# A change to a kernel

A Trainium2 kernel in raw Bass. Each change is traced through the code before it is run; then its result is given, and at the end why.

## The inputs

From the reference program:

~~~python
D_MODEL = 2048
BATCH = 1
SEQ = 256
DEPTH = 1
CHUNK = 64
SB_HEADS = 8
SB_HEAD_DIM = 128
SB_WIDTH = SB_HEADS * SB_HEAD_DIM
SB_QBLOCK = 128
HG_HEADS = 8
HG_KEY_DIM = 128
HG_VAL_DIM = 128
HG_WIDTH = HG_HEADS * HG_KEY_DIM
HG_VWIDTH = HG_HEADS * HG_VAL_DIM
RMS_EPS = 1e-6
PEER_HEADS = 8
PEER_HALF = 128
PEER_QDIM = 2 * PEER_HALF
N_KEYS = 128
N_EXPERTS = N_KEYS * N_KEYS
PEER_TOPK = 16
PEER_TOKBLOCK = 128
DEEPNORM_ALPHA = (2.0 * DEPTH) ** 0.25
DEEPNORM_BETA = (8.0 * DEPTH) ** -0.25
LN_EPS = 1e-5
IN_SIZES = (SB_WIDTH, SB_WIDTH, SB_WIDTH,
            HG_WIDTH, HG_WIDTH, HG_VWIDTH, HG_VWIDTH,
            D_MODEL, D_MODEL)
IN_OFFSETS = tuple(int(v) for v in np.cumsum(IN_SIZES)[:-1])
D_IN = int(sum(IN_SIZES))
kernel_name = "hybrid_sb_hgrn2_peer_deepnorm_block"
_drawn_inputs = setup_inputs
def setup_inputs(seed: int = 0) -> dict:
    key = jax.random.key(seed)
    ks = jax.random.split(key, 20)
    def nrm(k, shape, scale):
        return jax.random.normal(k, shape, jnp.float32) * scale
    L = DEPTH
    return {
        "x": nrm(ks[0], (BATCH, SEQ, D_MODEL), 1.0),
        "c": nrm(ks[1], (BATCH, D_MODEL), 1.0),
        "w_ada": nrm(ks[2], (L, D_MODEL, 6 * D_MODEL), 0.5 * D_MODEL ** -0.5),
        "b_ada": nrm(ks[3], (L, 6 * D_MODEL), 0.01),
        "w_in": nrm(ks[4], (L, D_MODEL, D_IN), D_MODEL ** -0.5),
        "hg_lb_logits": nrm(ks[5], (DEPTH + 1, HG_WIDTH), 0.1),
        "hg_norm_g": 1.0 + nrm(ks[6], (L, HG_VWIDTH), 0.02),
        "w_branch_a": nrm(ks[7], (L, SB_WIDTH, D_MODEL), SB_WIDTH ** -0.5),
        "w_branch_b": nrm(ks[8], (L, HG_VWIDTH, D_MODEL), HG_VWIDTH ** -0.5),
        "w_out": nrm(ks[9], (L, D_MODEL, D_MODEL), DEEPNORM_BETA * D_MODEL ** -0.5),
        "ln1_g": 1.0 + nrm(ks[10], (L, D_MODEL), 0.02),
        "ln1_b": nrm(ks[11], (L, D_MODEL), 0.02),
        "peer_wq": nrm(ks[12], (L, D_MODEL, PEER_HEADS * PEER_QDIM), D_MODEL ** -0.5),
        "peer_subkeys": nrm(ks[13], (L, PEER_HEADS, 2, N_KEYS, PEER_HALF), PEER_HALF ** -0.5),
        "peer_u": nrm(ks[14], (L, N_EXPERTS, D_MODEL), D_MODEL ** -0.5),
        "peer_v": nrm(ks[15], (L, N_EXPERTS, D_MODEL), DEEPNORM_BETA),
        "ln2_g": 1.0 + nrm(ks[16], (L, D_MODEL), 0.02),
        "ln2_b": nrm(ks[17], (L, D_MODEL), 0.02),
    }
def setup_inputs(seed=0):
    import zlib
    import numpy as np
    out = dict(_drawn_inputs(seed))
    spreads = {}
    factors = {'hg_norm_g': 3.181, 'ln2_g': 2.899, 'ln2_b': 2.826}
    for name, (base, spread) in spreads.items():
        noise = np.random.default_rng([zlib.crc32(name.encode()), seed]).standard_normal(out[name].shape)
        drawn = base * np.exp(spread * noise) if base else spread * noise
        out[name] = __import__('jax').numpy.asarray(drawn.astype(out[name].dtype))
    for name, factor in factors.items():
        out[name] = (out[name] * factor).astype(out[name].dtype)
    return out
~~~

## The kernel

This version passes the check below. Parts that the changes do not touch are left out, as marked.

~~~python
import itertools
import math
from contextlib import ExitStack, contextmanager
import numpy as np
import concourse.bass as bass
from concourse import mybir
F32 = mybir.dt.float32
U32 = mybir.dt.uint32
ALU = mybir.AluOpType
ACT = mybir.ActivationFunctionType
AX_X = mybir.AxisListType.X
ds = bass.ds
P = 128
TOKENS = 256
BLOCKS = TOKENS // P
D_MODEL = 2048
KT = D_MODEL // P
HEADS = 8
HEAD_DIM = 128
COLS = 256
PAIRS = HEADS * HEAD_DIM // COLS
CHUNK = KT * COLS
# ... lines 23 to 25 left out
TOPK = 16
SLOTS = HEADS * TOPK
N_KEYS = 128
# ... lines 29 to 35 left out
QUADS = 4
GROUP = P // QUADS
QCOLS = D_MODEL // QUADS
# ... lines 39 to 41 left out
Z_SCALE = 1.0 / math.sqrt(HEAD_DIM)
LOWEST = -3.0e38
EARLY_PAIRS = 3
# ... lines 45 to 53 stand in the diff
GATE0 = HGRN0 + 4 * PAIRS
GATES = D_MODEL // COLS
OUT0 = GATE0 + 3 * GATES
QUERY0 = OUT0 + D_MODEL // COLS
N_CHUNKS = QUERY0 + D_MODEL // COLS
C_IDENT = 0
C_ONES = C_IDENT + P
C_LATER = C_ONES + P
# ... lines 62 to 74 left out
    before = c[:, C_BEFORE:C_LEVELS].reshape(P, 3, P)
# ... lines 76 to 88 left out
class Steps:
    def __init__(self, engine, sem):
        self.engine, self.sem, self.base, self.n = engine, sem, 0, 0
    def step(self, instruction):
        instruction.then_inc(self.sem, 1)
        self.n += 1
    def settle(self):
        self.engine.wait_ge(*self.reached())
    def reached(self):
        return self.sem, self.base + self.n
    def link(self, instruction):
        self.step(instruction)
        self.settle()
    @contextmanager
    def loop(self, count, steps):
        before = self.base + self.n
# ... lines 105 to 109 left out
def block_kernel(nc, consts, x_rows, x_t, cond_cols, ada_early, ada_late, bias_cols, bias_late, w_early, weights, lb_logits, norm_gain,
                 ln_cols, ln_rows, subkeys_t, expert_u, expert_v, dense_u, x_mid, mod2, out):
    with ExitStack() as ctx:
        def sb(name, shape, dt=F32):
            return ctx.enter_context(nc.sbuf_tensor(name, shape, dt))
        def sem(name):
            return ctx.enter_context(nc.semaphore(name))
# ... lines 117 to 120 left out
        arena = sb("arena", [P, 7 * CHUNK])
        ring = [arena[:, s * CHUNK:(s + 1) * CHUNK].rearrange("p (k n) -> p k n", k=KT) for s in range(4)]
# ... lines 123 to 126 left out
        h2_t = arena[:, 6 * CHUNK:7 * CHUNK].rearrange("p (k t) -> p k t", k=KT)
# ... lines 128 to 130 left out
        xr = buf_a[:].rearrange("p (b n) -> p b n", b=BLOCKS)
# ... lines 132 to 135 left out
        h2 = buf_b[:].rearrange("p (b n) -> p b n", b=BLOCKS)
# ... lines 137 to 139 left out
        gate1, shift2, scale2 = (mod_rows[:, n * D_MODEL:(n + 1) * D_MODEL] for n in range(3))
        gate2q = mod_rows[:, 3 * D_MODEL:3 * D_MODEL + QCOLS]
        row = D_MODEL
        u_slot = [arena[:, s * row:(s + 1) * row] for s in (4, 5, 6, 7)] + [shift2]
# ... lines 144 to 152 left out
        ident, ones = cst[:, C_IDENT:C_ONES], cst[:, C_ONES:C_LATER]
        later = cst[:, C_LATER:C_BEFORE]
        before = cst[:, C_BEFORE:C_LEVELS]
# ... lines 156 to 169 left out
        gain2_col, bias2_col = cols[:, 194:210], cols[:, 210:226]
# ... lines 171 to 210 left out
        sk = part(2048).rearrange("p (c n) -> p c n", c=2 * HEADS)
        pq_t = [part(512) for _ in range(2)]
# ... lines 213 to 224 left out
        pos = sb("pos", [P, TOPK], U32)
        hilo = sb("hilo", [P, 2, TOPK], U32)
# ... lines 227 to 233 stand in the diff
        gates_q = part(BLOCKS * SLOTS).rearrange("p (b s) -> p b s", b=BLOCKS)
# ... lines 235 to 241 stand in the diff
        s_bias = sem("late_bias_loaded")
        loaded = [sem(f"slot{s}_loaded") for s in range(4)]
        used = [sem1(f"slot{s}_used") for s in range(4)]
# ... lines 245 to 259 left out
        s_on, s_tr, s_bt = sem("o_normed"), sem("o_transposed"), sem1("hgrn_ready")
        s_ea, s_eb, s_a, s_am, s_bm = sem1("ga_exp"), sem1("gb_exp"), sem("branch_a"), sem1("a_merged"), sem1("b_merged")
# ... lines 262 to 274 stand in the diff
        dense_used = [sem1(f"dense{s}_used") for s in range(2)]
        s_dact, s_tok, s_slot = sem("dense_act_ready"), sem("choice_transposed"), sem("choice_by_slot")
# ... lines 277 to 285 left out
        def wait_alone(engine, sem, value):
            engine.wait_ge(sem, value)
            engine.nop(nofuse=True)
        def wait_for_row(engine, row):
            engine.wait_ge(u_used[row % U_RING], 2 + row // U_RING)
        F_ATTN = (4, 4, 4, 4)
        F_HGRN = tuple(n + m * 2 for n, m in zip(F_ATTN, (1, 1, 1, 0)))
        F_GATE = tuple(n + PAIRS for n in F_HGRN)
        F_OUT = tuple(n + m * GATES for n, m in zip(F_GATE, (1, 1, 1, 0)))
        F_QUERY = tuple(n + 2 for n in F_OUT)
        F_END = tuple(n + m * 4 for n, m in zip(F_QUERY, (1, 1, 0, 0)))
# ... lines 297 to 303 stand in the diff
        def shares(steps, count):
            return {step: range(i * count // len(steps), (i + 1) * count // len(steps)) for i, step in enumerate(steps)}
        BEFORE_MASKS = 20
        DENSE_U_AT = shares(dense_steps[0], 4 * BEFORE_MASKS)
        for step, pieces in shares(dense_steps[1], 4 * (DENSE - BEFORE_MASKS)).items():
            DENSE_U_AT[step] = [4 * BEFORE_MASKS + i for i in pieces]
        DENSE_V_AT = shares(v_steps, 4 * DENSE)
        TOKENS_AT = shares(mask_steps, TOKENS)
        SOFT_AT = {choice_steps[4 * k - 2]: k for k in range(4, BLOCKS * HEADS)}
        BATCHES_OF_HEADS = [(0, 0, 1), (0, 1, 4), (0, 4, HEADS), (1, 0, HEADS)]
# ... lines 314 to 317 left out
        for step, pieces in DENSE_U_AT.items():
# ... lines 319 to 323 left out
        for step in row_order[:row_order.index((HEADS, TOPK - 1)) + 1]:
            if step in mask_steps and mask_steps.index(step) >= MIX_DELAY and mask_steps.index(step) % 4 == MIX_DELAY % 4:
                WEIGH_AT[step] = mixed
                DONE_TILES[mixed] = done
                mixed += 1
            for a in GELU_AT.get(step, ()):
                MIXED_AT.setdefault(step, []).append(a)
                DONE_TOKENS[a] = mixed * BATCH
# ... lines 332 to 337 stand in the diff
            sp.dma_start(cols[:, 128:160], bias_cols).then_inc(s_cols, 16)
            sp.dma_start(logits, lb_logits).then_inc(s_cols, 16)
            sp.dma_start(norm_col, norm_gain).then_inc(s_cols, 16)
            sp.dma_start(cols[:, 162:194], ln_cols).then_inc(s_cols, 16)
            for g in range(EARLY_STEPS):
                for a in range(2):
                    n = 2 * g + a
                    s = n % 4
                    sp.wait_ge(used[s], 1 + n // 4)
                    sp.dma_start(arena[:, s * CHUNK:(s + 1) * CHUNK], ada_early[n * P:(n + 1) * P, :]).then_inc(loaded[s], 16)
                sp.wait_ge(early_used[g % 2], 1 + g // 2)
                sp.dma_start(early_slot[g % 2].rearrange("p k n -> p (k n)"), w_early[g * P:(g + 1) * P, :])\
                    .then_inc(early_loaded[g % 2], 16)
                if g == 0:
                    sp.dma_start(buf_a[:], x_t).then_inc(s_x, 16)
            sp.dma_start(cst[:], consts).then_inc(s_const, 16)
            def stream(turns, first, slots, filled):
                with sp.Fori(0, turns) as i:
                    for s in slots:
                        sp.wait_ge(used[s], i + (1 + filled[s]))
                        sp.dma_start(arena[:, s * CHUNK:(s + 1) * CHUNK],
                                     weights[ds((i * len(slots) + first + s) * P, P), :]).then_inc(loaded[s], 16)
            stream(2, ATTN0, range(3), F_ATTN)
            stream(PAIRS, HGRN0, range(4), F_HGRN)
            stream(GATES, GATE0, range(3), F_GATE)
            sp.wait_ge(used[1], 1 + F_OUT[1])
            sp.dma_start(xr, x_rows).then_inc(s_xr, 16)
            stream(2, OUT0, range(4), F_OUT)
            sp.wait_ge(s_mg, 1 + GATES)
            sp.dma_start(sk, subkeys_t).then_inc(s_sk, 16)
            sp.wait_ge(s_row, 1 + 12)
# ... lines 369 to 375 stand in the diff
                sp.wait_ge(dense_used[a % 2], 1 + a // 2)
                sp.dma_start(dense_slot[a % 2], dense_u[a * P:(a + 1) * P, :]).then_inc(dense_loaded[a % 2], 16)
            def load_v_tile(a):
                t = DENSE + a
                sp.wait_ge(dense_used[t % 2], 1 + t // 2)
# ... lines 381 to 387 stand in the diff
                sp.dma_start(ln2q[j * GROUP:(j + 1) * GROUP], ln_rows[2:4, j * QCOLS:(j + 1) * QCOLS].partition_broadcast(GROUP))\
                    .then_inc(s_ln[1], 16)
            for a in range(2, DENSE):
                load_v_tile(a)
            for a in range(BLOCKS * QUADS):
                sp.wait_ge(s_fin, a + 1)
                for j in range(QUADS):
                    sp.dma_start(out[a * GROUP:(a + 1) * GROUP, j * QCOLS:(j + 1) * QCOLS],
                                 xo[j * GROUP:(j + 1) * GROUP, a // QUADS, a % QUADS]).then_inc(s_out, 16)
            sp.wait_ge(s_out, 16 * BLOCKS * QUADS * QUADS)
        @block.gpsimd
        def _(pool):
# ... lines 400 to 407 left out
            for g in range(2):
                with pool.Fori(0, KT // 2) as i:
                    for s in range(2):
                        pool.wait_ge(ada_used[s], i + (1 + g * KT // 2))
                        pool.dma_start(ada_slot[s], ada_late[ds((i * 2 + s) * P, P), g * ADA_COLS:(g + 1) * ADA_COLS])\
                            .then_inc(ada_loaded[s], 16)
            for s in range(2):
                pool.wait_ge(ada_used[s], 1 + KT)
            pool.dma_start(ln1, ln_rows[0:2, :].partition_broadcast(P)).then_inc(s_ln[0], 16)
            def gather_row(table, indices, n, e, slots, row_used, row_loaded):
                row = n * TOPK + e
                ring = len(slots)
                wait_alone(pool, row_used[row % ring], 1 + row // ring)
                column = n % HEADS * TOPK + e
                pool.indirect_dma_start(slots[row % ring], None, table,
                                        bass.IndirectOffsetOnAxis(ap=indices[:, n // HEADS, column:column + 1], axis=0),
                                        bounds_check=GATHERED - 1, oob_is_err=False)\
                    .then_inc(row_loaded[row % ring], 16)
            def gather_u(n, e):
# ... lines 427 to 444 stand in the diff
            for n in range(1, BLOCKS * HEADS):
                wait_alone(pool, s_ex, n + 1)
                for e in range(TOPK):
                    gather_u(n, e)
                    if e == 0 and n in (2, 5, HEADS + 1):
                        wait_alone(pool, s_exq, (2, 5, HEADS + 1).index(n) + 2)
# ... lines 451 to 457 left out
        def _(act_e):
# ... lines 459 to 461 left out
            run(cond_sig, cond_in, ACT.Exp, scale=-1.0).then_inc(s_sig, 1)
# ... lines 463 to 466 left out
            for g in range(EARLY_STEPS):
# ... lines 468 to 472 left out
                for k in range(2 * g, 2 * g + 2):
                    run(h_t[:, k], h_t[:, k], ACT.Identity, bias=shift1[:, k:k + 1], scale=scale1[:, k:k + 1]).then_inc(s_h, 1)
            def q_copy(pair, bank):
                run(qk_t[:, pair, 0], ps[:, bank, :].rearrange("p (h t) -> p h t", h=2), ACT.Copy, scale=Z_SCALE).then_inc(s_q, 1)
            def v_copy(pair):
                act_e.wait_ge(used[V_SLOTS[pair]], 1 + F_ATTN[V_SLOTS[pair]] + V_TURNS[pair] + 1)
                run(v_rows, ps[:, V_BANKS[pair], :].rearrange("p (b n) -> p b n", b=2), ACT.Copy).then_inc(s_v, 1)
# ... lines 480 to 483 left out
            for pair in range(PAIRS):
# ... lines 485 to 487 left out
                run(a_log, a_exp, ACT.Ln, bias=1.0).then_inc(s_log, 1)
# ... lines 489 to 492 left out
                if pair == EARLY_PAIRS - 1:
                    act_e.wait_ge(used[0], 1 + F_ATTN[0] + 2)
# ... lines 495 to 497 left out
            with me.loop(PAIRS, 5) as i:
                act_e.wait_ge(used[0], i + (1 + F_HGRN[0] + 1))
                act_e.wait_ge(s_bt, 1 + i)
                run(f_gate, ps[:, 0, :], ACT.Exp, scale=-1.0).then_inc(s_ef, 1)
                act_e.wait_ge(s_f, i * 2 + 2)
                run(f_log, f_gate, ACT.Ln).then_inc(s_lf, 1)
                act_e.wait_ge(used[1], i + (1 + F_HGRN[1] + 1))
                run(hq_t, ps[:, 1, :], ACT.Copy).then_inc(s_hq, 1)
# ... lines 506 to 508 left out
                act_e.wait_ge(used[2], i + (1 + F_HGRN[2] + 1))
                run(hv_rows, ps[:, 2, :].rearrange("p (b n) -> p b n", b=2), ACT.Copy).then_inc(s_hv, 1)
                act_e.wait_ge(s_cr, i + 1)
                run(cross_t, ps[:, 2, 0:256].rearrange("p (h t) -> p h t", h=2), ACT.Copy).then_inc(s_crr, 1)
# ... lines 513 to 518 left out
                run(rstd, rstd, ACT.Exp, scale=-0.5).then_inc(s_rs, 1)
                act_e.wait_ge(used[3], i + (1 + F_HGRN[3] + 1))
                run(g_exp, ps[:, 7, :], ACT.Exp, scale=-1.0).then_inc(s_eg, 1)
            with me.loop(GATES, 0) as i:
                act_e.wait_ge(used[0], i + (1 + F_GATE[0] + 1))
                act_e.wait_ge(s_am, 1 + i)
                run(ga_exp, ps[:, 0, :], ACT.Exp, scale=-1.0).then_inc(s_ea, 1)
                act_e.wait_ge(used[1], i + (1 + F_GATE[1] + 1))
                act_e.wait_ge(s_bm, 1 + i)
                run(gb_exp, ps[:, 1, :], ACT.Exp, scale=-1.0).then_inc(s_eb, 1)
            for n in range(12):
                act_e.wait_ge(s_mm, n + 1)
                run(mod_rows[:, n * 512:(n + 1) * 512], ps[:, 5 + n % 2, :], ACT.Copy).then_inc(s_row, 1)
            act_e.wait_ge(s_mm, 13)
            run(gate2q, ps[:, 5, :], ACT.Identity, bias=1.0).then_inc(s_row, 1)
            nc.scalar.preload_act_table_set("natural_log_exp_and_others")
            for b in range(BLOCKS):
                act_e.wait_ge(s_var, b + 1)
                me.link(run(ln_log[b], ln_mv[b][:, 1:2], ACT.Ln))
                run(ln_rstd[b], ln_log[b], ACT.Exp, scale=-0.5).then_inc(s_std, 1)
            act_e.wait_ge(s_std, BLOCKS)
            me.link(run(ln_log[1], ln_mv[1][:, 0:1], ACT.Copy, scale=-1.0))
# ... lines 541 to 552 stand in the diff
                run(own, own, ACT.Exp).then_inc(s_se, 1)
            def gelu(n):
                wait_for_row(act_e, (n + 1) * TOPK - 1)
                if n:
                    act_e.wait_ge(s_wgt, n)
                to_quads(lambda k, g: gel_q[k * GROUP:(k + 1) * GROUP, g * QUADS:(g + 1) * QUADS],
                         lambda k, g: act[n % 2][g * GROUP:(g + 1) * GROUP, k * QUADS:(k + 1) * QUADS], ACT.Gelu).then_inc(s_gel, 1)
            def to_quads(target, source, function):
# ... lines 561 to 566 left out
            def batch_to_quads(target, source, i):
                b, first, end = BATCHES_OF_HEADS[i]
# ... lines 569 to 572 left out
            def experts_to_quads(i):
                b, _, end = BATCHES_OF_HEADS[i]
                act_e.wait_ge(s_ex, b * HEADS + end)
                batch_to_quads(expert_q, expert, i).then_inc(s_exq, 1)
            def gates_to_quads(i):
                b, _, end = BATCHES_OF_HEADS[i]
                act_e.wait_ge(s_gl, b * HEADS + end)
                batch_to_quads(gates_q, gates_left, i).then_inc(s_gq, 1)
            def rstd_of_groups(turn, first, last):
                act_e.wait_ge(s_moment, turn + 1)
                me.link(run(q_log[:, first:last], q_mv[:, first:last, 1], ACT.Ln, bias=ln_eps))
                run(q_rstd[:, first:last], q_log[:, first:last], ACT.Exp, scale=-0.5).then_inc(s_std, 1)
# ... lines 585 to 599 left out
            def choice_by_slot(b):
# ... lines 601 to 606 left out
                run(minus_gate_t[:, t], ps[:, 6, 2 * P:3 * P], ACT.Copy, scale=-1.0).then_inc(s_slot, 1)
            def mask_cols(t):
# ... lines 609 to 611 left out
                me.link(run(distance[t // 2 % 2], keys, ACT.Abs, bias=minus_col_t[:, t:t + 1]))
                run(col_mask[:, t % MASKS], distance[t // 2 % 2], ACT.Relu, bias=gate_t[:, t:t + 1], scale=minus_gate_t[:, t:t + 1])\
                    .then_inc(s_col, 1)
            def keep(h, b, halves):
                s = h % 2
# ... lines 617 to 634 stand in the diff
                    act_e.wait_ge(used[s], 1 + F_QUERY[s] + h // 2 + 1)
# ... lines 636 to 643 stand in the diff
                if h == 0:
                    soft_exp(0)
                if h == 1:
                    experts_to_quads(0)
                if h == 3:
# ... lines 649 to 654 stand in the diff
                    soft_exp(3)
            for n in range(1, BLOCKS * HEADS):
# ... lines 657 to 682 left out
        def _(pe):
            mm = nc.tensor.matmul
# ... lines 685 to 697 left out
            for g in range(EARLY_STEPS):
                pe.wait_ge(used[(2 * g + 1) % 4], 2 + (2 * g + 1) // 4)
# ... lines 700 to 703 left out
                for k in range(2):
                    pe.wait_ge(s_h, 2 * g + k + 1)
                    for c in range(EARLY_TILES):
                        first, end = g == 0 and k == 0, g == EARLY_STEPS - 1 and k == 1
# ... lines 708 to 771 left out
            with pe.Fori(0, PAIRS) as i:
# ... lines 773 to 806 left out
                project_t(7, 3, h_t, halves=[1]).then_inc(used[3], 1)
# ... lines 808 to 812 left out
            with pe.Fori(0, GATES) as i:
                pe.wait_ge(loaded[0], i * 16 + (F_GATE[0] + 1) * 16)
                pe.wait_ge(s_ea, 1 + i)
                project_t(0, 0, h_t).then_inc(used[0], 1)
                pe.wait_ge(loaded[1], i * 16 + (F_GATE[1] + 1) * 16)
                pe.wait_ge(s_eb, 1 + i)
                project_t(1, 1, h_t).then_inc(used[1], 1)
                pe.wait_ge(loaded[2], i * 16 + (F_GATE[2] + 1) * 16)
# ... lines 821 to 823 left out
                project_t(3, 2, hgrn_t, BRANCH_KT, BRANCH_KT).then_inc(used[2], 1)
            def spread_mod_rows(which):
                for n in which:
                    if n > 1:
                        pe.wait_ge(s_row, n)
# ... lines 829 to 834 left out
                    mm(ps[:, 5 + n % 2, :], ones, mod_rows[:, n * 512:(n + 1) * 512], start=True, stop=True).then_inc(s_mm, 1)
            for s in range(2):
                pe.wait_ge(ada_used[s], 1 + KT)
            spread_mod_rows(range(4))
            pe.wait_ge(s_mg, 1 + GATES)
            for i in range(2):
                for s in range(4):
                    pe.wait_ge(loaded[s], (F_OUT[s] + i + 1) * 16)
                    if i:
                        pe.wait_ge(s_y, 2 + s)
                    project_rows(s, s, merged_t).then_inc(used[s], 1)
                    if (i, s) == (1, 0):
                        pe.wait_ge(s_modl, 16)
# ... lines 848 to 869 stand in the diff
                pe.wait_ge(v_loaded[row % V_RING], 16 * (row // V_RING + 1))
                for j in range(QUADS):
                    last = mm(ps[j * GROUP:(j + 1) * GROUP, n // HEADS * QUADS + g, :], spread_w[n % 2][:, e, :],
                              v_slot[row % V_RING][:, j * QCOLS:(j + 1) * QCOLS],
                              start=n % HEADS == 0 and e % QUADS == 0, stop=False, skip_group_check=True)
                last.then_inc(v_used[row % V_RING], 1)
            def turn_stats(turn, groups):
                pe.wait_ge(s_stat, turn + 1)
# ... lines 878 to 904 left out
            def transpose_choice(b):
# ... lines 906 to 909 left out
                nc.tensor.transpose(ps[:, 6, 2 * P:3 * P], gates[:, b, :], ident).then_inc(s_tok, 1)
            def spread_gates(t):
# ... lines 912 to 920 left out
                mm(ps[:, 6 + i % 2, t % BATCH * DENSE:(t % BATCH + 1) * DENSE], col_mask[:, t % MASKS], row_mask[i % 2][:, t % BATCH, :],
                   start=True, stop=True, skip_group_check=True).then_inc(s_gmm, 1)
            def score_half(h, c):
                s = h % 2
                for b in range(BLOCKS):
# ... lines 926 to 960 stand in the diff
                if n == FIRST_MASKS:
                    pe.wait_ge(s_gt, BLOCKS * HEADS)
# ... lines 963 to 981 left out
        def _(dve):
# ... lines 983 to 999 left out
            v.tensor_scalar(scale1_bias, scale1_bias, 1.0, None, ALU.add).then_inc(s_modc, 1)
            for g in range(EARLY_STEPS):
# ... lines 1002 to 1004 left out
                for a in range(2):
# ... lines 1006 to 1009 left out
                    for r in range(KT // 2):
# ... lines 1011 to 1013 left out
                        else:
                            row = v.scalar_tensor_tensor(out=total, in0=tile[:, r], scalar=factor, in1=total, op0=ALU.mult, op1=ALU.add)
# ... lines 1016 to 1048 left out
            with me.loop(PAIRS, 9) as i:
# ... lines 1050 to 1063 left out
                for h in range(2):
                    end = cum[:, h, 0, P - 1:P]
                    v.tensor_scalar(far[:, h, 0], cum[:, h, 0], -1.0, end, ALU.mult, ALU.add)
                    v.tensor_copy(far[:, h, 1], cum[:, h, 1])
                for n in range(LEVELS):
# ... lines 1069 to 1071 left out
                    end = c[:, :, 0, half - 1:half].to_broadcast([P, 256 // half, half])
# ... lines 1073 to 1116 left out
            with me.loop(GATES, 4) as i:
# ... lines 1118 to 1128 left out
                dve.wait_ge(used[2], i + (1 + F_GATE[2] + 1))
# ... lines 1130 to 1132 left out
                v.tensor_tensor(merged_t[:, ds(i * 2, 2), :], m_a.rearrange("p (h t) -> p h t", h=2),
                                m_b.rearrange("p (h t) -> p h t", h=2), ALU.add).then_inc(s_mg, 1)
            def gain_and_bias():
# ... lines 1136 to 1139 left out
                v.tensor_tensor(bias2_col, shifts, bias2_col, ALU.add).then_inc(s_colp, 1)
            dve.wait_ge(s_xr, 16)
            dve.wait_ge(s_row, 1 + 4)
            y = out_term
            for i in range(2):
                for s in range(4):
                    dve.wait_ge(used[s], i + (1 + F_OUT[s] + 1))
# ... lines 1147 to 1156 left out
                    if s % 2:
                        dve.wait_ge(s_y, i * 4 + (2 + s))
                        for b in range(BLOCKS):
                            me.step(v.bn_stats(ln_stats[b][:, i * 2 + s // 2:i * 2 + s // 2 + 1].rearrange("p a c -> p (a c)"),
                                               xr[:, b, (i * 4 + (s - 1)) * COLS:(i * 4 + (s + 1)) * COLS]))
            me.settle()
            def mean_and_variance(b):
                me.link(v.bn_aggr(ln_mv[b], ln_stats[b].rearrange("p a c -> p (a c)")))
                v.tensor_scalar(ln_mv[b][:, 1:2], ln_mv[b][:, 1:2], LN_EPS, None, ALU.add).then_inc(s_var, 1)
            for b in range(BLOCKS):
                mean_and_variance(b)
# ... lines 1168 to 1191 stand in the diff
                for value, scores in zip(values, source):
                    me.step(v.max(value[:, 0:8], scores))
                wait_alone(dve, *me.reached())
            def strike(values, indices, source, reduced):
                for j in range(len(source)):
                    me.step(v.max_index(indices[j][:, 0:8], values[j][:, 0:8], source[j]))
                    me.step(v.match_replace(reduced[j], values[j][:, 0:8], source[j], LOWEST))
                wait_alone(dve, *me.reached())
            def next8(values, indices, reduced):
                for value, left in zip(values, reduced):
                    me.step(v.max(value[:, 8:16], left))
                wait_alone(dve, *me.reached())
                for j in range(len(reduced)):
                    me.step(v.max_index(indices[j][:, 8:16], values[j][:, 8:16], reduced[j]))
                me.settle()
            def choice(k):
                b, h = k // HEADS, k % HEADS
                own = slice(h * TOPK, (h + 1) * TOPK)
# ... lines 1210 to 1220 stand in the diff
                wait_alone(dve, *me.reached())
                pairs, pairs_left = [cand.rearrange("p a c -> p (a c)")], [onehot[:, 0:256]]
                best8([best], pairs)
                strike([best], [pos[:]], pairs, pairs_left)
                yield
                next8([best], [pos[:]], pairs_left)
                v.tensor_scalar(gates[:, b, own], best, best[:, 0:1], None, ALU.subtract).then_inc(s_sd, 1)
                me.step(v.tensor_scalar(hilo[:, 0], pos[:], 4, None, ALU.logical_shift_right))
# ... lines 1229 to 1241 left out
            def normed_gates(k):
                b, h = k // HEADS, k % HEADS
                own = slice(h * TOPK, (h + 1) * TOPK)
                dve.wait_ge(s_se, k + 1)
                me.link(v.tensor_reduce(soft_sum, gates[:, b, own], AX_X, ALU.add))
# ... lines 1247 to 1249 left out
                v.scalar_tensor_tensor(out=gates_left[:, b, own], in0=halves_of[:, 0, b, own], scalar=float(FIRST_DENSE),
                                       in1=gates[:, b, own], op0=ALU.is_lt, op1=ALU.mult).then_inc(s_gl, 1)
# ... lines 1252 to 1263 stand in the diff
                dve.wait_ge(s_gel, n + 1)
                dve.wait_ge(s_gq, 1 + next(i for i, (c, first, end) in enumerate(BATCHES_OF_HEADS) if c == b and first <= h < end))
# ... lines 1266 to 1269 left out
                v.tensor_tensor(spread_w[n % 2], same_token.unsqueeze(1).to_broadcast([P, TOPK, GROUP]),
                                wgt_q.unsqueeze(2).to_broadcast([P, TOPK, GROUP]), ALU.mult).then_inc(s_wgt, 1)
                dve.wait_ge(s_wgt, n + 1)
            def add_to_rows(turn, groups):
                dve.wait_ge(s_xq, 16)
# ... lines 1275 to 1288 left out
            def moments(turn, groups):
                dve.wait_ge(s_turned, turn + 1)
# ... lines 1291 to 1295 left out
            def finish_group(turn, a):
                rows = xo[:, a // QUADS, a % QUADS]
                dve.wait_ge(s_ln[1], 16 * QUADS)
                dve.wait_ge(s_moment, turn + 1)
                me.link(v.scalar_tensor_tensor(out=rows, in0=rows, scalar=q_mv[:, a, 0:1], in1=ln2q[:, 0], op0=ALU.subtract, op1=ALU.mult))
                dve.wait_ge(s_std, BLOCKS + turn + 1)
# ... lines 1302 to 1352 left out
                    dve.wait_ge(s_dw, done // BATCH)
                    v.tensor_tensor(own, own, raw_act[a % 2][:, 0:done], ALU.mult).then_inc(s_raw, 1)
# ... lines 1355 to 1363 stand in the diff
                    reduce_row(n, e)
                    if n == 1 and e == 0:
                        weigh(0)
                    if (n, e) in choice_steps:
# ... lines 1368 to 1370 left out
                    if (n, e) in mask_steps:
                        step = mask_steps.index((n, e))
# ... lines 1373 to 1396 left out
def kernel(x, c, w_ada, b_ada, w_in, hg_lb_logits, hg_norm_g, w_branch_a, w_branch_b, w_out,
# ... lines 1398 to 1415 left out
    weights = np.concatenate([attention, woven(hg_f, hg_q, hg_i, hg_g), woven(gate_a, gate_b, branches),
# ... lines 1417 to 1442 left out
    x_mid = nc.dram_tensor("x_mid", (P, BLOCKS * D_MODEL), F32, kind="Internal").ap()
# ... lines 1444 to 1447 left out
~~~

## The check

Each version is built for the chip and then run in the instruction-level simulator with its race detector on. The run must end, and the outputs must be finite and agree with the reference within bounds. A version can fail by a data race, a semaphore race, a deadlock, NaN or inf, wrong values, a read of memory that it has not written, or a refusal by the build. The simulator fills memory that was never written with NaN and refuses most reads of bytes that still belong to an earlier tile. The race detector takes semaphore waits and drains, with what follows from them, as order. Queue order serves between TensorE's matmuls and transposes, except in the row-tile case below; on another engine it does not order a compute instruction's write after an earlier compute instruction's read, whatever the distance. It also counts as data races, when nothing orders them, two engines on one PSUM bank and 32-partition quadrant, reads included; two matmuls from different row tiles of one tiling mode into one bank and quadrant; and two Pool instructions in which different Q7 cores both read or both write the same 16 partitions, the cores being counted from each operand's start partition. A wait on an engine's compute instruction covers its earlier compute instructions. Most reads of SBUF or PSUM bytes last written under another tensor's name are refused, padding included.

## Change 1, to the kernel above

~~~diff
--- before.py
+++ after.py
@@ -45,9 +45,8 @@
 EARLY_TILES = EARLY_PAIRS * 2 * COLS // P
 EARLY_STEPS = KT // 2
 MOD_COLS = 4 * P
-TRANSPOSED_BANKS = (0, 1, 2, 3, 4, 7, 5, 0)
-BY_VECTOR = (0, 1, 3, 5)
-BY_SCALAR = (2, 4, 6, 7)
+TURNED = 4
+QUERY_ORDER = tuple(4 * (2 * i + c) + k for i in range(2) for k in range(4) for c in range(2))
 V_BANKS, V_SLOTS, V_TURNS = (7, 2, 2, 2), (0, 1, 2, 2), (0, 0, 0, 1)
 ATTN0 = 0
 HGRN0 = ATTN0 + PAIRS + 2
@@ -227,7 +226,7 @@
         expert = sb("expert", [P, BLOCKS, SLOTS], U32)
         mod2_rows = rest[0:2 * KT, 0, :]
         first_source = pq_t[1][:, 0:256].rearrange("p (c n) -> p c n", c=2)
-        late = pq_t[0][:, 0:256].rearrange("p (c n) -> p c n", c=2)
+        first_query = pq_t[1][:, 256:512]
         act = [part(TOPK) for _ in range(2)]
         gel_q, wgt_q = part(TOPK), part(TOPK)
         gates_left = part(BLOCKS * SLOTS).rearrange("p (b s) -> p b s", b=BLOCKS)
@@ -235,7 +234,7 @@
         col_t = part(TOKENS)
         distance = [pq_t[1][:, n * N_KEYS:(n + 1) * N_KEYS] for n in range(2)]
         raw_act = [pq_t[0][:, n * TOKENS:(n + 1) * TOKENS] for n in range(2)]
-        products = [xr[:, 1], sk.rearrange("p c n -> p (c n)")]
+        products = [h2[:, 1], xr[:, 1], xr[:, 1]] + [sk.rearrange("p c n -> p (c n)")] * (BLOCKS * HEADS - 3)
         expert_q = sb("expert_q", [P, BLOCKS, SLOTS], U32)
         ps = ctx.enter_context(nc.psum_tensor("ps", [P, 8, 512], F32))
         s_const, s_x, s_cols = sem("const_loaded"), sem("x_loaded"), sem("cols_loaded")
@@ -262,13 +261,14 @@
         s_mm, s_row, s_mg = sem("mod_row_products"), sem1("mod_rows_ready"), sem1("merged_ready")
         s_xr, s_ln, s_sk = sem("x_rows_loaded"), [sem("ln1_loaded"), sem("ln2_loaded")], sem("subkeys_loaded")
         s_modst, s_modl, s_mcol, s_colp = sem("mod_row_stored"), sem("mod_rows_loaded"), sem("mod2_cols_turned"), sem("norm_cols_ready")
-        s_x1, s_mid, s_xq = sem("x_mid_ready"), sem("x_mid_stored"), sem("x_quads_loaded")
+        s_x1, s_mid, s_xq = sem("x_mid_ready"), [sem("x_mid0_stored"), sem("x_mid1_stored")], sem("x_quads_loaded")
         s_stat, s_turned, s_moment = sem("quad_stats_ready"), sem("quad_stats_turned"), sem("row_moments_ready")
         s_y, s_var, s_std, s_xn, s_fin = sem1("out_added"), sem("ln_var"), sem("ln_rstd"), [sem("x_normed0"), sem("x_normed1")], sem("rows_final")
-        s_h2, s_h2p = sem("h2_ready"), sem("x_transposed")
+        s_h2, s_h2p, s_h2r = sem("h2_rows_ready"), sem("x_transposed"), sem("h2_turned_back")
         s_h2v, s_h2a = sem("h2t_by_vector"), sem("h2t_by_scalar")
         s_pq, s_ks, s_kept = sem("pq_ready"), sem("key_scores"), sem("scores_kept")
-        s_half, s_pq_half, s_ks_half, s_first = sem("query_half"), sem("pq_half_ready"), sem("key_scores_half"), sem("first_scores_kept")
+        s_q0, s_q0r, s_q0t, s_pq0 = sem("first_query"), sem("first_query_rows"), sem("first_query_turned"), sem("first_pq_ready")
+        s_ks0, s_first = sem("first_key_scores"), sem("first_scores_kept")
         s_sd, s_se, s_ex, s_gt = sem("soft_in"), sem("soft_exp"), sem("experts_ready"), sem("gates_ready")
         s_exq, s_gq, s_gl = sem("experts_in_quads"), sem("gates_in_quads"), sem("gathered_gates_ready")
         dense_loaded = [sem(f"dense{s}_loaded") for s in range(2)]
@@ -297,7 +297,7 @@
         FIRST_MASKS = 5
         FIRST_BESIDE = 8
         row_order = [(n, e) for n in range(BLOCKS * HEADS) for e in range(TOPK)]
-        choice_steps = row_order[1:TOPK // 2:2] + [row_order[TOPK + i * 64 // 56] for i in range(56)]
+        choice_steps = row_order[4:12:2] + [row_order[TOPK + i * 64 // 56] for i in range(56)]
         dense_steps = [row_order[TOPK + FIRST_BESIDE + 1:5 * TOPK], row_order[5 * TOPK:9 * TOPK - 4]]
         mask_steps = [(n, e) for n in range(FIRST_MASKS, HEADS + 1) for e in range(TOPK)]
         v_steps = [(n, e) for n in range(HEADS + 2, HEADS + 6) for e in range(TOPK)]
@@ -332,6 +332,10 @@
                 done += 1
         DONE_TILES[mixed] = done
         assert done == DENSE and mixed == BATCHES - 1, (done, mixed)
+        def store_residual(engine, b):
+            for g in range(QUADS):
+                engine.dma_start(x_mid.rearrange("(j t) (a c) -> a t j c", t=GROUP, c=QCOLS)[b * QUADS + g],
+                                 xr[g * GROUP:(g + 1) * GROUP, b].rearrange("t (j c) -> t j c", j=QUADS)).then_inc(s_mid[b], 16)
         @block.sync
         def _(sp):
             sp.dma_start(cols[:, 0:16], cond_cols).then_inc(s_cols, 16)
@@ -369,7 +373,13 @@
             sp.dma_start(mod2, mod_rows[0:1, D_MODEL:3 * D_MODEL]).then_inc(s_modst, 16)
             sp.wait_ge(s_modst, 16)
             sp.dma_start(mod2_rows, mod2.rearrange("o (j p) -> (o j) p", p=P)).then_inc(s_modl, 16)
-            stream(4, QUERY0, range(2), F_QUERY)
+            for c in range(HEADS):
+                s = c % 2
+                sp.wait_ge(used[s], 1 + F_QUERY[s] + c // 2)
+                sp.dma_start(arena[:, s * CHUNK:(s + 1) * CHUNK], weights[(QUERY0 + c) * P:(QUERY0 + c + 1) * P, :]).then_inc(loaded[s], 16)
+                if c == 2:
+                    sp.wait_ge(s_x1, 2)
+                    store_residual(sp, 1)
             for s in range(2):
                 sp.wait_ge(used[s], 1 + F_END[s])
             for a in range(DENSE):
@@ -381,7 +391,8 @@
                 sp.dma_start(dense_slot[t % 2], expert_v[GATHERED + a * P:GATHERED + (a + 1) * P, :]).then_inc(dense_loaded[t % 2], 16)
             for a in range(2):
                 load_v_tile(a)
-            sp.wait_ge(s_mid, 16 * BLOCKS * QUADS)
+            for b in range(BLOCKS):
+                sp.wait_ge(s_mid[b], 16 * QUADS)
             sp.dma_start(xq.rearrange("p b g c -> p (b g c)"), x_mid).then_inc(s_xq, 16)
             sp.wait_ge(s_gmm, TOKENS)
             for j in range(QUADS):
@@ -427,18 +438,16 @@
                 gather_row(expert_u, expert, n, e, u_slot, u_used, u_loaded)
             def gather_v(n, e):
                 gather_row(expert_v, expert_q, n, e, v_slot, v_used, v_loaded)
-            for b in range(BLOCKS):
-                pool.wait_ge(s_x1, b + 1)
-                for g in range(QUADS):
-                    pool.dma_start(x_mid.rearrange("(j t) (a c) -> a t j c", t=GROUP, c=QCOLS)[b * QUADS + g],
-                                   xr[g * GROUP:(g + 1) * GROUP, b].rearrange("t (j c) -> t j c", j=QUADS)).then_inc(s_mid, 16)
+            pool.wait_ge(s_x1, 1)
+            store_residual(pool, 0)
             wait_alone(pool, s_ex, 1)
             for e in range(TOPK):
                 if e == U_RING - 1:
-                    wait_alone(pool, s_h2, BLOCKS)
+                    wait_alone(pool, s_modst, 16)
                 gather_u(0, e)
                 early = e - (TOPK - 2 * V_RING + 1)
                 if early == 0:
+                    wait_alone(pool, s_x1, 2)
                     wait_alone(pool, s_exq, 1)
                 if early >= 0 and early % 2 == 0:
                     gather_v(0, early // 2)
@@ -541,12 +550,13 @@
             me.link(run(ln_log[1], ln_log[1], ACT.Copy, scale=ln_rstd[1]))
             run(xr[:, 1], xr[:, 1], ACT.Identity, bias=ln_log[1], scale=ln_rstd[1]).then_inc(s_xn[1], 1)
             act_e.wait_ge(s_colp, 1)
-            for j in BY_SCALAR:
-                act_e.wait_ge(s_h2p, j + 1)
-                for k in (2 * j, 2 * j + 1):
-                    last = run(h2_t[:, k], ps[:, TRANSPOSED_BANKS[j], k % 2 * TOKENS:(k % 2 + 1) * TOKENS], ACT.Identity,
-                               bias=bias2_col[:, k:k + 1], scale=gain2_col[:, k:k + 1])
-                last.then_inc(s_h2a, 1)
+            def h2_cols_by_scalar(b):
+                for g in (1, 3):
+                    act_e.wait_ge(s_h2p, b * TURNED + g + 1)
+                    for k in range(4 * g, 4 * g + 4):
+                        run(h2_t[:, k, b * P:(b + 1) * P], ps[:, g, k % 4 * P:(k % 4 + 1) * P], ACT.Identity,
+                            bias=bias2_col[:, k:k + 1], scale=gain2_col[:, k:k + 1]).then_inc(s_h2a, 1)
+            h2_cols_by_scalar(0)
             def soft_exp(k):
                 own = gates[:, k // HEADS, k % HEADS * TOPK:(k % HEADS + 1) * TOPK]
                 act_e.wait_ge(s_sd, k + 1)
@@ -617,18 +627,28 @@
                 return run(kept_scores[b][:, 2 * h + halves.start:2 * h + halves.stop, :],
                            ps[:, 4 + b, (2 * s + halves.start) * N_KEYS:(2 * s + halves.stop) * N_KEYS].rearrange("p (c n) -> p c n", n=N_KEYS),
                            ACT.Copy)
-            def first_scores():
-                act_e.wait_ge(s_half, 1)
-                run(pq_t[0][:, 0:TOKENS], ps[:, 6, 0:TOKENS], ACT.Copy).then_inc(s_pq_half, 1)
-                act_e.wait_ge(s_ks_half, 1)
-                run(first_source[:, 0, :], ps[:, 4, 0:N_KEYS], ACT.Copy).then_inc(s_first, 1)
-                me.step(keep(0, 1, slice(0, 1)))
-                act_e.wait_ge(used[0], 1 + F_QUERY[0] + 1)
-                run(pq_t[0][:, TOKENS:2 * TOKENS], ps[:, 7, TOKENS:2 * TOKENS], ACT.Copy).then_inc(s_pq, 1)
-                act_e.wait_ge(s_ks, 1)
-                run(first_source[:, 1, :], ps[:, 4, N_KEYS:2 * N_KEYS], ACT.Copy).then_inc(s_first, 1)
-                keep(0, 1, slice(1, 2)).then_inc(s_kept, 1)
-            first_scores()
+            def h2_rows(b, groups):
+                for g in groups:
+                    act_e.wait_ge(s_h2r, b * TURNED + g + 1)
+                    run(h2[:, b, g * 512:(g + 1) * 512], ps[:, g, :], ACT.Copy).then_inc(s_h2, 1)
+            def first_query_rows(b):
+                act_e.wait_ge(s_q0, b + 1)
+                run(first_query, ps[:, 6 + b, 0:2 * P], ACT.Copy).then_inc(s_q0r, 1)
+            def first_pq(b):
+                act_e.wait_ge(s_q0t, b + 1)
+                return run(pq_t[0].rearrange("p (c t) -> p c t", c=2)[:, :, b * P:(b + 1) * P],
+                           ps[:, 6 + b, 2 * P:4 * P].rearrange("p (c t) -> p c t", c=2), ACT.Copy)
+            first_query_rows(0)
+            first_pq(0).then_inc(s_pq0, 1)
+            act_e.wait_ge(s_ks0, 1)
+            run(first_source, ps[:, 4, 0:2 * N_KEYS].rearrange("p (c n) -> p c n", c=2), ACT.Copy).then_inc(s_first, 1)
+            h2_cols_by_scalar(1)
+            first_query_rows(1)
+            h2_rows(0, (0, 1))
+            first_pq(1).then_inc(s_pq, 1)
+            h2_rows(0, (2, 3))
+            act_e.wait_ge(s_ks, 1)
+            keep(0, 1, slice(0, 2)).then_inc(s_kept, 1)
             for h in range(HEADS):
                 s = h % 2
                 if h:
@@ -636,8 +656,7 @@
                     run(pq_t[s], ps[:, 6 + s, :], ACT.Copy).then_inc(s_pq, 1)
                     act_e.wait_ge(s_ks, h + 1)
                     if h == 1:
-                        act_e.wait_ge(s_h2, 1)
-                        act_e.wait_ge(s_mid, 16 * BLOCKS * QUADS)
+                        act_e.wait_ge(s_mid[0], 16 * QUADS)
                     for b in range(BLOCKS):
                         last = keep(h, b, slice(0, 2))
                     last.then_inc(s_kept, 1)
@@ -649,6 +668,8 @@
                     soft_exp(1)
                     gates_to_quads(0)
                 if h == 5:
+                    wait_for_row(act_e, TOPK - 1)
+                    h2_rows(1, range(TURNED))
                     gelu(0)
                     soft_exp(2)
                 if h == 6:
@@ -848,22 +869,49 @@
                         nc.tensor.transpose(ps[:, 4, 0:2 * KT], mod2_rows, ident[0:2 * KT, 0:2 * KT]).then_inc(s_mcol, 1)
                     if i == 0:
                         spread_mod_rows(((4, 5, 6), (7, 8), (9, 10), (11, 12))[s])
-            def transposed(b, j):
-                for k in (2 * j, 2 * j + 1):
-                    last = nc.tensor.transpose(ps[:, TRANSPOSED_BANKS[j], k % 2 * TOKENS + b * P:k % 2 * TOKENS + (b + 1) * P],
-                                               xr[:, b, k * P:(k + 1) * P], ident)
+            def turn(b, groups):
+                pe.wait_ge(s_xn[b], 1)
+                for g in groups:
+                    for k in range(4 * g, 4 * g + 4):
+                        last = nc.tensor.transpose(ps[:, g, k % 4 * P:(k % 4 + 1) * P], xr[:, b, k * P:(k + 1) * P], ident)
+                    last.then_inc(s_h2p, 1)
+            def turn_back(b, groups):
+                for g in groups:
+                    for k in range(4 * g, 4 * g + 4):
+                        last = nc.tensor.transpose(ps[:, g, k % 4 * P:(k % 4 + 1) * P], h2_t[:, k, b * P:(b + 1) * P], ident)
+                    last.then_inc(s_h2r, 1)
+            def query_of_first(b):
+                for i, k in enumerate(QUERY_ORDER):
+                    pe.wait_ge(s_h2a if k // 4 % 2 else s_h2v, b * KT // 2 + i // 2 + 1)
+                    last = mm(ps[:, 6 + b, 0:2 * P], h2_t[:, k, b * P:(b + 1) * P], ring[0][:, k, :], start=i == 0, stop=i == KT - 1)
+                last.then_inc(s_q0, 1)
+            def turn_query(b):
+                pe.wait_ge(s_q0r, b + 1)
+                for c in range(2):
+                    last = nc.tensor.transpose(ps[:, 6 + b, (2 + c) * P:(3 + c) * P], first_query[:, c * P:(c + 1) * P], ident)
+                last.then_inc(s_q0t, 1)
+            def score_first(b):
+                for c in range(2):
+                    last = mm(ps[:, 4 + b, c * N_KEYS:(c + 1) * N_KEYS], pq_t[0][:, c * TOKENS + b * P:c * TOKENS + (b + 1) * P],
+                              sk[:, c, :], start=True, stop=True)
                 return last
-            pe.wait_ge(s_colp, 1)
-            for first, end in ((0, 6), (6, 8)):
-                pe.wait_ge(s_xn[0], 1)
-                if first:
-                    pe.wait_ge(s_h2v, 1)
-                for j in range(first, end):
-                    transposed(0, j)
-                pe.wait_ge(s_xn[1], 1)
-                for j in range(first, end):
-                    transposed(1, j).then_inc(s_h2p, 1)
+            turn(0, range(TURNED))
+            pe.wait_ge(loaded[0], (F_QUERY[0] + 1) * 16)
+            pe.wait_ge(s_row, 1 + 13)
+            query_of_first(0)
+            turn(1, (0, 1))
+            turn_query(0)
+            turn(1, (2, 3))
             pe.wait_ge(s_sk, 16)
+            pe.wait_ge(s_pq0, 1)
+            score_first(0).then_inc(s_ks0, 1)
+            query_of_first(1)
+            nc.tensor.nop().then_inc(used[0], 1)
+            turn_back(0, (0, 1))
+            turn_query(1)
+            turn_back(0, (2, 3))
+            pe.wait_ge(s_pq, 1)
+            score_first(1).then_inc(s_ks, 1)
             def weigh_row(n, e):
                 row = n * TOPK + e
                 g = e // QUADS
@@ -926,35 +974,29 @@
                     last = mm(ps[:, 4 + b, (2 * s + c) * N_KEYS:(2 * s + c + 1) * N_KEYS],
                               pq_t[s][:, c * TOKENS + b * P:c * TOKENS + (b + 1) * P], sk[:, 2 * h + c, :], start=True, stop=True)
                 return last
-            for h in range(HEADS):
+            for h in range(1, HEADS):
                 s = h % 2
                 pe.wait_ge(loaded[s], (F_QUERY[s] + h // 2 + 1) * 16)
                 for i in range(4):
                     for k in range(8 * (i % 2), 8 * (i % 2) + 8):
-                        if h == 0 and i < 2 and k % 2 == 0:
-                            if k // 2 in BY_VECTOR:
-                                pe.wait_ge(s_h2v, BY_VECTOR.index(k // 2) + 1)
-                            else:
-                                pe.wait_ge(s_h2a, BY_SCALAR.index(k // 2) + 1)
-                        last = mm(ps[:, 6 + max(s, i // 2 if h == 0 else 0), i // 2 * TOKENS:(i // 2 + 1) * TOKENS], ring[s][:, k, i // 2 * P:(i // 2 + 1) * P],
+                        last = mm(ps[:, 6 + s, i // 2 * TOKENS:(i // 2 + 1) * TOKENS], ring[s][:, k, i // 2 * P:(i // 2 + 1) * P],
                                   h2_t[:, k, :], start=k == 0, stop=k == KT - 1)
                     if i == 3:
                         last.then_inc(used[s], 1)
-                    if h == 0 and i == 1:
-                        last.then_inc(s_half, 1)
-                    if h == 0 and i == 2:
-                        pe.wait_ge(s_pq_half, 1)
-                        score_half(h, 0).then_inc(s_ks_half, 1)
                     if h == HEADS - 2 and i == 0:
                         pe.wait_ge(s_wgt, 1)
+                        pe.wait_ge(s_h2, BLOCKS * TURNED)
                     if h >= HEADS - 2:
                         weigh_row(0, 4 * (h - HEADS + 2) + i)
                 pe.wait_ge(s_pq, h + 1)
                 if h > 1:
                     pe.wait_ge(s_kept, h - 1)
-                for c in range(1 if h == 0 else 0, 2):
+                for c in range(2):
                     last = score_half(h, c)
                 last.then_inc(s_ks, 1)
+                if h == 4:
+                    pe.wait_ge(s_h2, TURNED)
+                    turn_back(1, range(TURNED))
             pe.wait_ge(s_kept, HEADS)
             for n in range(1, BLOCKS * HEADS + 1):
                 pe.wait_ge(s_wgt, n)
@@ -1168,24 +1210,21 @@
             dve.wait_ge(s_std, 1)
             v.tensor_scalar(xr[:, 0], xr[:, 0], ln_mv[0][:, 0:1], ln_rstd[0], ALU.subtract, ALU.mult).then_inc(s_xn[0], 1)
             dve.wait_ge(s_colp, 1)
-            for j in BY_VECTOR:
-                dve.wait_ge(s_h2p, j + 1)
-                for k in (2 * j, 2 * j + 1):
-                    last = v.tensor_scalar(h2_t[:, k], ps[:, TRANSPOSED_BANKS[j], k % 2 * TOKENS:(k % 2 + 1) * TOKENS],
-                                           gain2_col[:, k:k + 1], bias2_col[:, k:k + 1], ALU.mult, ALU.add)
-                last.then_inc(s_h2v, 1)
-            dve.wait_ge(s_h2p, KT // 2)
-            dve.wait_ge(s_ln[0], 16)
-            for b in range(BLOCKS):
+            def h2_cols_by_vector(b):
+                for g in (0, 2):
+                    dve.wait_ge(s_h2p, b * TURNED + g + 1)
+                    for k in range(4 * g, 4 * g + 4):
+                        v.tensor_scalar(h2_t[:, k, b * P:(b + 1) * P], ps[:, g, k % 4 * P:(k % 4 + 1) * P],
+                                        gain2_col[:, k:k + 1], bias2_col[:, k:k + 1], ALU.mult, ALU.add).then_inc(s_h2v, 1)
+            def residual_rows(b):
+                dve.wait_ge(s_ln[0], 16)
                 dve.wait_ge(s_xn[b], 1)
+                dve.wait_ge(s_h2p, (b + 1) * TURNED)
                 me.link(v.tensor_tensor(xr[:, b], xr[:, b], ln1[:, 0], ALU.mult))
                 v.tensor_tensor(xr[:, b], xr[:, b], ln1[:, 1], ALU.add).then_inc(s_x1, 1)
-            def modulated_rows(b):
-                dve.wait_ge(s_row, 1 + 13)
-                dve.wait_ge(s_x1, b + 1)
-                me.link(v.scalar_tensor_tensor(out=h2[:, b], in0=scale2, scalar=1.0, in1=xr[:, b], op0=ALU.add, op1=ALU.mult))
-                v.tensor_tensor(h2[:, b], h2[:, b], shift2, ALU.add).then_inc(s_h2, 1)
-            modulated_rows(0)
+            h2_cols_by_vector(0)
+            residual_rows(0)
+            h2_cols_by_vector(1)
             def spread(a, n):
                 return a.unsqueeze(2).to_broadcast([P, n, TOPK])
             def best8(values, source):
@@ -1210,11 +1249,10 @@
                 values, indices = [top_v[:, c] for c in range(2)], [top_i[:, c] for c in range(2)]
                 source = [first_source[:, c] if k == 0 else kept_scores[b][:, 2 * h + c, :] for c in range(2)]
                 left = [rest[:, c] for c in range(2)]
-                for own_halves in ((slice(0, 1), slice(1, 2)) if k == 0 else (slice(0, 2),)):
-                    wait_alone(dve, *((s_first, own_halves.stop) if k == 0 else (s_kept, h + 1)))
-                    best8(values[own_halves], source[own_halves])
-                    strike(values[own_halves], indices[own_halves], source[own_halves], left[own_halves])
-                    next8(values[own_halves], indices[own_halves], left[own_halves])
+                wait_alone(dve, *((s_first, 1) if k == 0 else (s_kept, h + 1)))
+                best8(values, source)
+                strike(values, indices, source, left)
+                next8(values, indices, left)
                 yield
                 me.step(v.tensor_copy(top_if, top_i[:]))
                 me.step(v.tensor_tensor(cand, spread(top_v[:, 0], TOPK), top_v[:, 1].unsqueeze(1).to_broadcast([P, TOPK, TOPK]), ALU.add))
@@ -1252,12 +1290,16 @@
             def reduce_row(n, e):
                 row = n * TOPK + e
                 s = row % U_RING
+                if n % HEADS == 0 and e == 0:
+                    dve.wait_ge(s_h2, (n // HEADS + 1) * TURNED)
+                if n == 1 and e == 0:
+                    dve.wait_ge(s_mid[1], 16 * QUADS)
                 if n == 3 and e == 0:
                     dve.wait_ge(s_kept, HEADS)
                 if row:
                     dve.wait_ge(u_used[(row - 1) % U_RING], 2 + (row - 1) // U_RING)
                 dve.wait_ge(u_loaded[s], 16 * (row // U_RING + 1))
-                v.tensor_tensor_reduce(out=products[n > 2], in0=u_slot[s], in1=h2[:, n // HEADS], scale=1.0, scalar=0.0,
+                v.tensor_tensor_reduce(out=products[n], in0=u_slot[s], in1=h2[:, n // HEADS], scale=1.0, scalar=0.0,
                                        op0=ALU.mult, op1=ALU.add, accum_out=act[n % 2][:, e:e + 1]).then_inc(u_used[s], 1)
             def weigh(n):
                 b, h = n // HEADS, n % HEADS
@@ -1355,9 +1397,7 @@
             picks = choices()
             for _ in range(4):
                 next(picks)
-            modulated_rows(1)
-            dve.wait_ge(s_h2, BLOCKS)
-            dve.wait_ge(s_mid, 16 * BLOCKS * QUADS)
+            residual_rows(1)
             block0 = block0_rows()
             for n in range(BLOCKS * HEADS):
                 for e in range(TOPK):
~~~

### Trace

1. Hunks in order.
- Constants: `TRANSPOSED_BANKS` and its two lists go; `TURNED`, `QUERY_ORDER` come.
- `late` goes; `first_query` takes `pq_t[1][:, 256:512]`.
- `products`: `h2[:, 1]` for n=0, `xr[:, 1]` for n=1,2, then `sk`.
- Semaphores: `s_mid` splits by block; `s_h2r`, `s_q0`, `s_q0r`, `s_q0t`, `s_pq0`, `s_ks0` are new.
- `choice_steps`: the first four move to rows 4, 6, 8, 10.
- SP: the query stream is unrolled, with the block 1 store after c=2.
- Pool: stores block 0 only; `s_modst` and `s_x1` replace `s_h2`.
- ACT: column copies per block (banks 1, 3), first query, `h2_rows`.
- PE: `turn`, `turn_back`, `query_of_first`, a nop that increments `used[0]`; head loop from 1.
- DVE: column copies (banks 0, 2), `residual_rows`, one `s_first` wait, new waits in `reduce_row`.

2. PE lost its `s_colp` wait. `turn(0, ...)` writes banks 0-3, read last by DVE in the out projection. Its wait `s_xn[0] >= 1` is on a DVE instruction issued after all those reads and after `me.settle()`. DVE waits `s_colp` before applying gains, and so does ACT. Banks 0-3 are free.

3. `QUERY_ORDER` begins 0,4,1,5,2,6,3,7,8,12 and ends 11,15. At i=0 PE waits `s_h2v` 1 (k=0), at i=1 `s_h2a` 1 (k=4), at i=8 `s_h2v` 5 (k=8), at i=15 `s_h2a` 8 (k=15). DVE writes k=0..3, 8..11; ACT writes 4..7, 12..15, one increment each. For b=1 the offset `b * KT // 2` is 8. Counts match, and the 16 matmuls cover each k once.

4. Are banks 0-3 reused too soon? `turn(1, (0, 1))` follows `query_of_first(0)`, which has waited for all eight copies on each engine. `turn_back(0, ...)` follows `query_of_first(1)`, which waited for 16 each. `turn_back(1, ...)` waits `s_h2` 4, the four ACT reads of block 0. `weigh_row(0, 0)` writes bank 0 at h=6 after `s_h2` 8. Each bank has its reader behind a wait.

5. Banks 4-7. Mod rows used 5 and 6; `pe.wait_ge(s_row, 1 + 13)` covers ACT's last read of 5. Bank 6: matmul columns 0:256, ACT copies after `s_q0`, PE transposes into 256:512 after `s_q0r`, ACT reads after `s_q0t`. Bank 7 repeats this for b=1. Bank 4 is written after `s_pq0`; its earlier reader (the modulation columns on DVE) precedes `s_h2v`. Bank 5 is read by `keep(0, 1, ...)`, and PE's h=1 scores wait `s_pq` 2, which ACT issues after that read. The Trainium skill counts a collision per bank and quadrant; no unordered pair turns up here.

6. Does `first_query_rows(1)` overwrite rows still being transposed? It waits `s_q0` 2, a later PE matmul than `turn_query(0)`, and ACT already waited `s_q0t` 1. Closed. Does h=1's `run(pq_t[1], ...)` overwrite `first_source` under DVE's choice(0)? At h=0 ACT runs `soft_exp(0)`, waiting `s_sd` 1, which DVE increments after its reads of the source.

7. Layout: `query_of_first` gives [token, 256]; each 128 half is transposed into column block 2+c, and `first_pq` places it at `c*256 + b*128`, where `score_first` reads it. `turn_back` puts column block k at `k*128` of the token row, so `h2_rows` yields the rows that `modulated_rows` gave: gains and biases per column. Values agree up to rounding.

8. `products[0]` is `h2[:, 1]`. Rows 0-15 write it; ACT's `h2_rows(1, ...)` follows `wait_for_row(act_e, TOPK - 1)`, that is `u_used[0] >= 5`. Row 128 reads it after `s_h2` 8. For n=1 the target is `xr[:, 1]`, read by SP's store; `dve.wait_ge(s_mid[1], 16 * QUADS)` closes that. n=3 waits `s_kept` 8 before overwriting `sk`. In `residual_rows`, PE's reads of xr are held by `s_h2p` 4, then 8.

9. `shift2` as fifth U slot: the remaining reader is SP's store to mod2, and Pool waits `s_modst` 16, which follows `s_row` 13. The V slots are not printed; `s_x1` 2 precedes the first V gather, so ln1's readers are done. kept_scores' places are not printed either; ACT still waits for the block 0 store before keeping h=1.

10. Deadlock? SP at c=2 needs `used[0]` from the nop, then `s_x1` 2. DVE gives that after four picks, which need `s_first` (ACT after `s_ks0`) and `soft_exp(0)` at most; ACT reaches it with PE through `score_first(1)`, chunk 0 alone. Then rows of n=0 need `s_h2` 4, gathers, `s_exq` 1 at h=1, choice(1) with `s_kept` 2. ACT at h=5 needs row 15 and `s_h2r` 8; PE turns back after h=4, needing only `s_h2` 4. DVE's weigh(0) needs gelu(0), before `soft_exp(2)`. PE at h=6 then gets `s_wgt` 1 and `s_h2` 8. No cycle.

11. Counts: `used[0]` gets the nop plus h=2,4,6, four in all, as `F_END` asks. `s_pq`, `s_ks`, `s_kept` each start at 1 from the first head. Each `s_mid[b]` gets 4×16 = 64, as waited for.

12. The nop: `nc.tensor.nop().then_inc(used[0], 1)` frees slot 0 while `query_of_first(1)` may still be reading `ring[0]`. By the Trainium skill's PSUM page, a nop's increment is not a completion signal on the chip. SP then loads chunk 2 over slot 0. Under the check's rule, though, a wait on an engine's compute instruction covers its earlier compute instructions, and the nop stands behind the matmuls on that queue. So the check most likely sees order; the chip's guarantee is weaker. This stays the open point.

13. SP's store keeps the access pattern Pool used, with c contiguous and partitions in dim 0; legal on that queue. New transposes are fp32 into PSUM, and the copies are ACT and DVE reads of PSUM. Nothing is refused.

14. Weighing: every moved buffer has a closing wait, and no deadlock is found. The riskiest access is SP's write to slot 0 behind the nop, closed in the check by the engine-order rule. If it fails, a data race there comes first. A pass is forecast.

Verdict before the run: it passes the check (chance of passing: 66 in 100).

### Result

The version failed with a data race.

~~~text
RaceCondition: Single-core race (core 0)
WRITE(arena) without proper synchronization with prior op READ(arena) which is PE instruction #2246, but this WRITE is only synchronized with PE instructions through #2245. The current op is SDMA packets on HWDGE queue of SP (qSPDynamicHW) engines 0,1,2,3,4,5,6,7,8,9,10,11,12,13,14,15 (#91 on engine 0).
Prior Instruction I-6011 :  PE Matmult wait:S[h2t_by_vector]>=9 out=[dt.float32@ps_set+3584:[[4096, 128], [1, 256]]] in=[dt.float32@arena_set:[[28672, 128], [1, 256]], dt.float32@arena_set+24704:[[28672, 128], [1, 128]]] start_tensor_calc=True stop_tensor_calc=False tile_size=(128, 128) tile_position=(0, 0) 
Current Instruction I-306 :  SP DMACopy wait:S[slot0_used]>=22 out=[dt.float32@arena_set:[[28672, 128], [1, 4096]]] in=[dt.float32@weights_set+29360128:[[4096, 128], [1, 4096]]] queue=qSPDynamicHW mode=Copy oob_is_err=True cce_op=AluOpType.bypass single_packet=False ant_dge_precooked=True  update:S[slot0_loaded]+=16
~~~

## Trying a fix

Step 12 found this. The matmul is `query_of_first(1)` at i=0 (wait 9, bank 7, `ring[0]`); the write is c=2 into slot 0, released by `used[0]` from the nop. The increment must sit on a later TensorE instruction; the final matmul's update is taken by `s_q0`.

~~~diff
--- before.py
+++ after.py
@@ -880,4 +880,6 @@
                     for k in range(4 * g, 4 * g + 4):
                         last = nc.tensor.transpose(ps[:, g, k % 4 * P:(k % 4 + 1) * P], h2_t[:, k, b * P:(b + 1) * P], ident)
+                        if (b, k) == (0, 0):
+                            last.then_inc(used[0], 1)
                     last.then_inc(s_h2r, 1)
             def query_of_first(b):
@@ -907,5 +909,4 @@
             score_first(0).then_inc(s_ks0, 1)
             query_of_first(1)
-            nc.tensor.nop().then_inc(used[0], 1)
             turn_back(0, (0, 1))
             turn_query(1)
~~~

The first transpose of `turn_back(0, (0, 1))` follows all sixteen matmuls on `ring[0]`, and its completion covers them. It carries no other increment, because `s_h2r` sits on k=3. `used[0]` still gains one here and one each at h=2, 4 and 6. No wait is added, and none stands between the old nop and this transpose, so no new cycle arises. The risk is a second fault behind this one, likely in left-out aliases of `h2`, `part` or the V slots. Chance of passing: 77 in 100.

The patched version passed the check.

The run confirms that `used[0]` on the first transpose of `turn_back(0, (0, 1))` closes the race and that no second fault follows in the check; the patched version was not run on a chip. It cures the fault, adds no wait and gives up no part of the change, though slot 0 is freed one transpose after the last matmul that reads it. "The increment must sit on a later TensorE instruction" overstates: a PE wait for `s_q0` 2 before the nop would also order it (not run). No other printed nop carries an increment.

## Why change 1 failed

By the Trainium skill's PSUM page, a nop is a sequencer instruction: earlier engine instructions need only be dispatched before it, not complete, so its increment is no completion signal. An increment on an engine instruction fires on completion, and TensorE matmuls complete in program order. Before the change, `last.then_inc(used[s], 1)` sat on a matmul that read this chunk.

A chip is exposed too: chunk 2 may land in slot 0 while matmuls still read it (not run).

The trace in hindsight. Step 12 found the place and, though it left the point open, judged it wrongly. It cited the PSUM page on nops, then set it aside with "Under the check's rule, though, a wait on an engine's compute instruction covers its earlier compute instructions, and the nop stands behind the matmuls on that queue". It assumed without support that a nop counts as an engine instruction. The same page gives a nop that increments a semaphore after a matmul as its example of a sequence that is "not safe".

The printed code showed the rest. `nc.tensor.nop()` directly follows `query_of_first(1)`, whose last matmul increments only `s_q0`, and PE has no wait between them that would show those matmuls complete. For slot 0, SP waits only on `used[0]`.

Step 14 repeated the error with "closed in the check by the engine-order rule", and its "every moved buffer has a closing wait" is false for slot 0. Step 11's count of four increments on `used[0]` is right, and the patched version keeps it, but a count does not show what an increment proves.

To carry over. When a change frees a buffer by an increment on a nop with no wait for the readers and no drain before it, treat it as proof of dispatch only. Look for the increment on the last reading engine instruction, on a later matmul or transpose of the same TensorE queue, or on a drain.
